# A change to a kernel

A Trainium2 kernel in Tile for eight cores. Each change is traced through the code before it is run; then its result is given, and at the end why.

## The inputs

From the reference program:

~~~python
D_MODEL = 1024
BATCH = 1
SEQ = 1024
DEPTH = 2
CTX_LEN = 256
GRID_W = 64
BLOCK = 128
WINDOW = 128
RET_HEADS = 4
RET_DK = 128
RET_DV = 128
RET_W = RET_HEADS * RET_DV
HEAD_DIM = 64
WIN_Q_HEADS = 8
WIN_KV_HEADS = 2
AX_Q_HEADS = 8
AX_KV_HEADS = 2
WIN_W = WIN_Q_HEADS * HEAD_DIM
AX_W = AX_Q_HEADS * HEAD_DIM
ROPE_BASE = 10000.0
EPS = 1e-6
NEG = -1e30
IN_SIZES = (RET_HEADS * RET_DK, RET_HEADS * RET_DK, RET_W, RET_W,
            WIN_W, WIN_KV_HEADS * HEAD_DIM, WIN_KV_HEADS * HEAD_DIM, WIN_W,
            AX_W, AX_KV_HEADS * HEAD_DIM, AX_KV_HEADS * HEAD_DIM, AX_W,
            3 * D_MODEL)
IN_W = sum(IN_SIZES)
kernel_name = 'hybrid_retention_window_axial_dit_block'
_drawn_inputs = setup_float32
def setup_float32(seed: int = 0) -> dict:
    key = jax.random.key(0)
    ks = jax.random.split(key, 20)
    f32 = jnp.float32
    nrm = lambda k, shp: jax.random.normal(k, shp, f32)
    base_decay = 1.0 - 2.0 ** (-5.0 - jnp.arange(RET_HEADS, dtype=f32))
    base_logit = jnp.log(base_decay / (1.0 - base_decay))
    return {
        'x': nrm(ks[0], (BATCH, SEQ, D_MODEL)),
        'c': nrm(ks[1], (BATCH, D_MODEL)),
        'ctx': nrm(ks[2], (BATCH, CTX_LEN, D_MODEL)),
        'c_ctx': nrm(ks[3], (D_MODEL,)),
        'norm_w': 1.0 + 0.02 * nrm(ks[4], (DEPTH, D_MODEL)),
        'w_mod': nrm(ks[5], (DEPTH, D_MODEL, 3 * D_MODEL)) * (0.5 * D_MODEL ** -0.5),
        'b_mod': 0.01 * nrm(ks[6], (DEPTH, 3 * D_MODEL)),
        'w_in': nrm(ks[7], (DEPTH, D_MODEL, IN_W)) * D_MODEL ** -0.5,
        'ret_decay_fwd': base_logit[None] + 0.05 * nrm(ks[8], (DEPTH, RET_HEADS)),
        'ret_decay_bwd': base_logit[None] + 0.05 * nrm(ks[9], (DEPTH, RET_HEADS)),
        'win_sink': 0.5 * nrm(ks[10], (DEPTH, WIN_Q_HEADS)),
        'ax_q_gain': 1.0 + 0.02 * nrm(ks[11], (DEPTH, HEAD_DIM)),
        'ax_k_gain': 1.0 + 0.02 * nrm(ks[12], (DEPTH, HEAD_DIM)),
        'w_proj_ret': nrm(ks[13], (DEPTH, RET_W, D_MODEL)) * RET_W ** -0.5,
        'w_proj_win': nrm(ks[14], (DEPTH, WIN_W, D_MODEL)) * WIN_W ** -0.5,
        'w_proj_ax': nrm(ks[15], (DEPTH, AX_W, D_MODEL)) * AX_W ** -0.5,
        'w_out': nrm(ks[16], (DEPTH, D_MODEL, D_MODEL)) * D_MODEL ** -0.5,
        'final_norm_w': 1.0 + 0.02 * nrm(ks[17], (D_MODEL,)),
    }
def setup_float32(seed=0):
    import zlib
    import numpy as np
    out = dict(_drawn_inputs(seed))
    spreads = {}
    factors = {'norm_w': 8.0,
     'b_mod': 6.82,
     'win_sink': 8.0,
     'ax_q_gain': 8.0,
     'ax_k_gain': 8.0,
     'final_norm_w': 2.876}
    for name, (base, spread) in spreads.items():
        noise = np.random.default_rng([zlib.crc32(name.encode()), seed]).standard_normal(out[name].shape)
        drawn = base * np.exp(spread * noise) if base else spread * noise
        out[name] = __import__('jax').numpy.asarray(drawn.astype(out[name].dtype))
    for name, factor in factors.items():
        out[name] = (out[name] * factor).astype(out[name].dtype)
    return out
def setup_inputs():
    return {k: jnp.asarray(v).astype(jnp.bfloat16) for k, v in setup_float32(0).items()}
~~~

## The kernel

This version passes the check below. Parts that the changes do not touch are left out, as marked.

~~~python
import numpy as np
import ml_dtypes
from concourse import bass, mybir
F32 = mybir.dt.float32
BF = mybir.dt.bfloat16
FH = mybir.dt.float16
AF = mybir.ActivationFunctionType
OP = mybir.AluOpType
AX = mybir.AxisListType
ALL8 = ("core_a", "core_b", "hbm")
EPS = 1e-6
GROUPS = [list(range(8))]
C_RQ, C_RK, C_RV, C_RG = 0, 512, 1024, 1536
C_WQ, C_WK, C_WG = 2048, 2560, 2816
C_AQ, C_AK, C_AG = 3328, 3840, 4096
C_MG = 4608
def input_shard_spec():
    return {
        "x": (None, ALL8, None),
        "ctx": (None, ALL8, None),
        "w_mod": (None, None, ALL8),
    }
# ... lines 23 to 81 left out
    def words(a, dt):
        return np.ascontiguousarray(a.astype(dt)).view(f32)
# ... lines 84 to 89 left out
def kernel(tc, ins, outs):
# ... lines 91 to 100 left out
    with ExitStack() as es:
        cp = es.enter_context(tc.sbuf_pool(name="const", bufs=1))
        wp = es.enter_context(tc.sbuf_pool(name="wts", bufs=7))
        wk = es.enter_context(tc.sbuf_pool(name="work", bufs=1))
        pp = es.enter_context(tc.psum_pool(name="pp", bufs=4))
        ps = es.enter_context(tc.psum_pool(name="ps", bufs=2))
        cur = [None]
        def stage(name):
            if cur[0] is not None:
                cur[0].__exit__(None, None, None)
            cur[0] = nc.named_scope(name) if name else None
            if name:
                cur[0].__enter__()
        def ct(shape, dt, name, tag=None):
            return cp.tile(shape, dt, name=name, tag=tag or name)
        def f32t(name):
            return wk.tile([128, 512], F32, name=name, tag="F", bufs=6)
        def fht(name, dt=FH):
            return wk.tile([128, 512], dt, name=name, tag="H", bufs=6)
        def wt(shape, dt, name, bufs=1, tag=None):
            return wk.tile(shape, dt, name=name, tag=tag or name, bufs=bufs)
        def ppt(dt=F32, name="ppt"):
            return pp.tile([128, 512 if dt == F32 else 1024], dt, name=name, tag="pp")
        def s2t(name="s2"):
            return ps.tile([128, 2, 512], F32, name=name, tag="s2")
        def tt(eng, out, a, b, op):
            return eng.tensor_tensor(out, a, b, op)
        stage("loads")
        xc_tok = wp.tile([128, 8, 512], BF, name="xc_tok", tag="w")
# ... lines 130 to 132 left out
        packc = ct([16, 128], BF, "packc")
        identb = ct([128, 128], BF, "identb")
        wmod = [wp.tile([128, 8, 512], BF, name="wmod0", tag="w"), None]
        act.dma_start(out=packc[0:8, :], in_=ins["c"].rearrange("a (r p) -> (a r) p", p=128))
        nc.sync.dma_start(out=identb[:], in_=d_ident[:, :])
        act.dma_start(out=packc[8:16, :], in_=ins["c_ctx"].rearrange("(r p) -> r p", p=128))
        nc.sync.dma_start(out=x_tok, in_=ins["x"][0])
        act.dma_start(out=c_tok, in_=ins["ctx"][0])
        nc.sync.dma_start(out=wmod[0][:, :, 0:384], in_=ins["w_mod"][0].rearrange("(k p) n -> p k n", p=128))
        act.preload_act_table_set("exp_and_others")
        act.dma_start(out=pack[0:48, :], in_=ins["b_mod"].rearrange("l (r p) -> (l r) p", p=128))
        act.dma_start(out=pack[48:64, :], in_=ins["norm_w"].rearrange("l (r p) -> (l r) p", p=128))
        act.dma_start(out=pack[64:66, :].rearrange("l (u d) -> l u d", u=2), in_=ins["ax_q_gain"][:, :].unsqueeze(1).to_broadcast([2, 2, 64]))
        act.dma_start(out=pack[66:68, :].rearrange("l (u d) -> l u d", u=2), in_=ins["ax_k_gain"][:, :].unsqueeze(1).to_broadcast([2, 2, 64]))
        def wchunk(parts, name):
            w = wp.tile([128, 8, 512], BF, name=name, tag="w")
            off = 0
            for l, a, b in parts:
                nc.sync.dma_start(
                    out=w[:, :, off:off + b - a],
                    in_=ins["w_in"][l].rearrange("(k p) n -> p k n", p=128)[:, :, a:b],
                )
                off += b - a
            return w
        w_kv0 = wchunk([(0, C_WK, C_WK + 256), (0, C_AK, C_AK + 256)], "w_kv0")
        ccore = ct([128, 900], F32, "ccore")
        cshare = ct([128, 1360], F32, "cshare")
        avec = ct([128, 16], BF, "avec")
        sinkbc = ct([128, 16], BF, "sinkbc")
        ropeh = ccore[:, 0:320].bitcast(FH).rearrange("p (a b) -> p a b", b=160)
        rope = ccore[:, 320:640].rearrange("p (a b) -> p a b", b=160)
        masks = ccore[:, 640:896].bitcast(BF).rearrange("p (a b) -> p a b", b=128)
        hot = ccore[:, 896:900]
        perm = cshare[:, 0:64].bitcast(FH)
        blk = cshare[:, 64:128].bitcast(BF)
        identh = cshare[:, 128:192].bitcast(FH)
        mask4 = cshare[:, 192:512].bitcast(BF).rearrange("p (a b) -> p a b", b=160)
        diff = cshare[:, 512:768].rearrange("p (a b) -> p a b", b=128)
        keep = cshare[:, 768:896].bitcast(FH).rearrange("p (a b) -> p a b", b=128)
        tcol = cshare[:, 896:904]
        qrow = cshare[:, 904:1224].rearrange("p (a b) -> p a b", b=160)
        hot8 = cshare[:, 1224:1232]
        ident32 = cshare[:, 1232:1360]
        ones_b = ct([128, 128], BF, "ones_b")
        dve.memset(ones_b[:], 1.0)
        blk32 = ct([128, 128], F32, "blk32")
        ones_h2 = ct([128, 128], FH, "ones_h2")
        dve.memset(ones_h2[:], 1.0)
        ones_h = ct([128, 64], FH, "ones_h")
        dve.memset(ones_h[:], 1.0)
        eps_t = ct([128, 1], F32, "eps_t")
        dve.memset(eps_t[:], EPS)
        one_t = ct([128, 1], F32, "one_t")
        dve.memset(one_t[:], 1.0)
        stage("mod0")
        es.enter_context(tc.manual_schedule(engines={mybir.EngineType.PE, mybir.EngineType.Activation}))
        up = tc.manual_schedule(engines={mybir.EngineType.DVE, mybir.EngineType.Pool})
        up.__enter__()
        pk = ppt(BF)
        pe.transpose(pk[:, 0:16], packc[:, :], identb[0:16, 0:16])
        cT = ct([128, 16], F32, "cT")
        dve.tensor_copy(cT[:], pk[:, 0:16])
        cT = cT[:]
        th = ct([128, 16], F32, "th")
        act.activation(th[:], cT, AF.Tanh, scale=0.5)
        sil = ct([128, 16], F32, "sil")
        silr = ct([128, 8, 4], FH, "silr")
        dve.scalar_tensor_tensor(silr[:, :, 0:2], th[:].rearrange("p (c k) -> p k c", c=2), 1.0, cT.rearrange("p (c k) -> p k c", c=2), OP.add, OP.mult)
        dve.scalar_tensor_tensor(sil[:], th[:], 1.0, cT, OP.add, OP.mult)
        tt(dve, silr[:, :, 2:4], sil[:].rearrange("p (c k) -> p k c", c=2), silr[:, :, 0:2], OP.subtract)
        vec = ct([128, 68], F32, "vec")
        def load_vec():
            pk = ppt(BF)
            pe.transpose(pk[:, 0:68], pack[0:68, :], identb[0:68, 0:68])
            dve.tensor_copy(vec[:], pk[:, 0:68])
        mods = []
        modg = [ct([128, 24, 2], F32, f"modg{l}") for l in range(2)]
        def do_mod_send(l):
            m = ppt()
            for t in range(3):
                for k in range(8):
                    pe.matmul(m[:, t * 4:t * 4 + 4], lhsT=wmod[l][:, k, t * 128:(t + 1) * 128], rhs=silr[:, k, :],
                              start=(k == 0), stop=(k == 7))
            ms = ct([128, 12], F32, f"mods{l}")
            act.activation(ms[:], m[:, 0:12], AF.Copy, scale=0.5)
            rb = ct([128, 8, 12], F32, f"modr{l}")
            with tc.collective(replica_groups=GROUPS, shared_outs=[rb[:]], sems=1) as cc:
                cc.remote_dma_broadcast_einops(rb[:], ms[:], remote_sem=cc.sems[0], repeat="R p f -> S p R f")
                cc.wait_inc(cc.sems[0], 16, acquire=[rb[:]])
            mods.append(ms)
            return rb
        def do_mod_fin(l, rb):
            rv = rb[:].rearrange("p r (t c) -> p (r t) c", c=4)
            tt(dve, modg[l][:], rv[:, :, 0:2], rv[:, :, 2:4], OP.add)
            tt(dve, modg[l][:], modg[l][:], vec[:, l * 24:l * 24 + 24].unsqueeze(2).to_broadcast([128, 24, 2]), OP.add)
            A = ct([128, 8, 2], F32, f"modA{l}")
            dve.scalar_tensor_tensor(A[:], modg[l][:, 8:16, :], 1.0, vec[:, 48 + 8 * l:56 + 8 * l].unsqueeze(2).to_broadcast([128, 8, 2]), OP.add, OP.mult)
            gt = ct([128, 8, 2], F32, f"modG{l}")
            dve.tensor_scalar(gt[:], modg[l][:, 16:24, :], 0.25, None, OP.mult)
            return A, modg[l][:, 0:8, :], gt
        act.preload_act_table_set("natural_log_exp_and_others")
# ... lines 234 to 266 left out
        def late_consts():
            dve.tensor_copy(av[:], avec[:])
            dve.tensor_copy(mask4c[:].rearrange("p (h q) -> p h q", h=4), mask4[:, :, 0:32])
            tt(dve, sk32[:].rearrange("p l g h -> p l (g h)"), sinkbc[:].rearrange("p (l x) -> p l x", l=2), hot8.unsqueeze(1).to_broadcast([128, 2, 8]), OP.mult)
            dve.tensor_reduce(sc32[:], sk32[:], AX.X, OP.add)
            dve.tensor_copy(sinkcol[:], sc32[:])
            dve.tensor_reduce(sink8[:], sc32[:], AX.X, OP.add)
            dve.tensor_scalar(sink8[:], sink8[:], 8.0, None, OP.mult)
            dve.tensor_scalar(sinkbc8[:], sinkbc[:], 8.0, None, OP.mult)
        fd = deque()
        def decay_tables(l):
            if l == 0:
                act.activation(lg[:], av[:], AF.Abs)
                act.activation(lg[:], lg[:], AF.Exp, scale=-1.0)
                act.activation(lg[:], lg[:], AF.Ln, bias=one_t[:])
                dve.tensor_scalar(av[:], av[:], 0.0, None, OP.min)
                tt(dve, lg[:], av[:], lg[:], OP.subtract)
            L = ct([128, 8], F32, f"L{l}")
            dve.tensor_copy(L[:].rearrange("p (d h) -> p d h", d=2), lg[:].rearrange("p (d l h) -> p d l h", d=2, l=2)[:, :, l, :])
            kd = ct([128, 2, 2, 4], F32, f"kd{l}")
            for ty in range(2):
                for d in range(2):
                    act.activation(kd[:, ty, d, :], L[:, d * 4:d * 4 + 4], AF.Exp, scale=tcol[:, ty * 2 + d:ty * 2 + d + 1])
            gam = ct([128, 2, 8], F32, f"gam{l}")
            act.activation(gam[:, 0, :], L[:], AF.Exp, scale=128.0)
            act.activation(gam[:, 1, :], L[:], AF.Exp, scale=32.0)
            gs = ct([128, 2, 2, 4], F32, f"gs{l}")
            tt(dve, gs[:].rearrange("p a b c -> p (a b) c"), gam[:].rearrange("p a (d h) -> p (a d) h", d=2),
               hot.unsqueeze(1).to_broadcast([128, 4, 4]), OP.mult)
            gsel = ct([128, 4], F32, f"gsel{l}")
            dve.tensor_reduce(gsel[:], gs[:].rearrange("p a b c -> p (a b) c"), AX.X, OP.add)
            srow = None
            if l == 0:
                sr = ppt()
                pe.matmul(sr[:, 0:2], lhsT=mask4c[:], rhs=sinkcol[:, l, :], start=True, stop=True)
                srow = ct([128, 2], F32, "srow")
                dve.tensor_scalar(srow[:], sr[:, 0:2], 8.0, None, OP.mult)
            D = ct([128, 2, 4, 128], FH, f"D{l}")
            qd = ct([128, 2, 4, 160], FH, f"qd{l}")
            for d in range(2):
                for h in range(4):
                    i = d * 4 + h
                    fd.append(lambda d=d, h=h, i=i: act.activation(qd[:, d, h, :], qrow[:, d, :], AF.Exp, scale=L[:, i:i + 1]))
            for d in range(2):
                for h in range(4):
                    i = d * 4 + h
                    fd.append(lambda d=d, h=h, i=i: act.activation(D[:, d, h, :], diff[:, d, :], AF.Exp, scale=L[:, i:i + 1]))
                fd.append(lambda d=d: tt(pool, D[:, d], D[:, d], keep[:, d].unsqueeze(1).to_broadcast([128, 4, 128]), OP.mult))
            return D, qd, kd, gsel, srow
        def regroup(t0, nt, dst, src):
            out = []
            for g in range(2):
                a, b = max(t0, 2 * g), min(t0 + nt, 2 * g + 2)
                if a >= b:
                    continue
                for odd in range(2):
                    h0 = 2 * (a - 2 * g) + odd
                    h1 = 2 * (b - 1 - 2 * g) + odd + 1
                    out.append((dst[g * 64:g * 64 + 64, h0:h1:2], src[odd * 64:odd * 64 + 64, a - t0:b - t0]))
            return out
        def scols(w, base, t):
            return w[:, :, base + t * 128:base + (t + 1) * 128]
        def proj(out, wap, hs, n0, n1):
            n = len(hs) * 8
            i = 0
            for k in range(8):
                for h in hs:
                    pe.matmul(out, lhsT=wap[:, k], rhs=h[:, k, n0:n1], start=(i == 0), stop=(i == n - 1))
                    i += 1
        def h_sq(xt, k0, nk, n, sq):
            act.activation(sq[:, k0:k0 + nk, 0:n], xt[:, k0:k0 + nk, 0:n], AF.Square)
        def h_rstd(sq, n):
            m = ppt()
            for k in range(8):
                pe.matmul(m[:, 0:n], lhsT=ones_b[:], rhs=sq[:, k, 0:n], start=(k == 0), stop=(k == 7))
            r = wt([128, 160], F32, "rst")
            act.activation(r[:, 0:n], m[:, 0:n], AF.Ln, scale=1.0 / 1024, bias=eps_t[:])
            act.activation(r[:, 0:n], r[:, 0:n], AF.Exp, scale=-0.5)
            return r
        def layer(l, xT, sqx, wts):
            first = l == 0
            Q = 160 if first else 128
            NC = 6 if first else 4
            NW = NC // 2
            fa, fb = deque(), deque()
            def fill(q, n=1):
                for _ in range(n):
                    if q:
                        q.popleft()()
                    elif q is fa and fb:
                        fb.popleft()()
            def v3(ap, b):
                return ap.rearrange("p (a b) -> p a b", b=b)
            stage(f"L{l}_h")
            if first:
                pass
            rst = h_rstd(sqx, 160)
            hh = wt([128, 8, 160], FH, "hh")
            hl = wt([128, 8, 160], FH, "hl") if first else None
            xr = v3(wt([128, 24, 160], FH, "h32", tag="tm")[:, 0:16, :].rearrange("p a b -> p (a b)").bitcast(F32), 160)
            if first:
                mod[0] = do_mod_fin(0, modrb)
            A, Bv, Gt = mod[l]
            def affine(k, cc):
                t0, t1 = ((0, 128), (128, 160))[cc]
                return xr[:, k, t0:t1], A[:, k, cc:cc + 1], Bv[:, k, cc:cc + 1], hh[:, k, t0:t1]
            for k0 in (0, 4):
                ks = slice(k0, k0 + 4)
                tt(dve, xr[:, ks], xT[:, ks], rst[:].unsqueeze(1).to_broadcast([128, 4, 160]), OP.mult)
                for k in range(k0, k0 + 4):
                    x_, a_, b_, o_ = affine(k, 1)
                    pool.tensor_scalar(o_, x_, a_, b_, OP.mult, OP.add)
                    x_, a_, b_, o_ = affine(k, 0)
                    if k % 2:
                        act.activation(o_, x_, AF.Identity, scale=a_, bias=b_)
                    else:
                        dve.tensor_scalar(o_, x_, a_, b_, OP.mult, OP.add)
            if first:
                for k0 in (0, 4):
                    ks = slice(k0, k0 + 4)
                    for k in range(k0, k0 + 4):
                        x_, a_, b_, o_ = affine(k, 0)
                        if k % 2:
                            act.activation(x_, x_, AF.Identity, scale=a_, bias=b_)
                        else:
                            dve.tensor_scalar(x_, x_, a_, b_, OP.mult, OP.add)
                        x_, a_, b_, o_ = affine(k, 1)
                        dve.tensor_scalar(x_, x_, a_, b_, OP.mult, OP.add)
                    tt(dve, hl[:, ks], xr[:, ks], hh[:, ks], OP.subtract)
                dve.tensor_copy(blk32[:], blk)
                late_consts()
            hs = [hh, hl] if first else [hh]
            def head_sq(src, m):
                sq = (f32t("hr_sqf") if first else fht("hr_sq", BF))[:, 0:m]
                act.activation(sq, src, AF.Square)
                return sq
            def head_rms(src, sq, m, gain):
                mp = ppt()
                pe.matmul(mp[:, 0:m], lhsT=(blk32[:] if first else blk), rhs=sq, start=True, stop=True)
                r = f32t("hr_r")[:, 0:m]
                act.activation(r, mp[:, 0:m], AF.Ln, bias=eps_t[:])
                act.activation(r, r, AF.Exp, scale=-0.5)
                xn = f32t("hr_x")[:, 0:m]
                dve.scalar_tensor_tensor(xn, src, gain, r, OP.mult, OP.mult)
                return xn
            def rope1(src, m):
                xh = fht("r_xh")[:, 0:m]
                act.copy(xh, src)
                xl = None
                if first:
                    xl = fht("r_xl")[:, 0:m]
                    tt(dve, xl, src, xh, OP.subtract)
                return src, xh, xl
            def rope2(pre, nt, n, dst_hi, dst_lo, t0=None):
                src, xh, xl = pre
                m = nt * n
                sp = ppt()
                pe.matmul(sp[:, 0:m], lhsT=perm, rhs=xh, start=True, stop=not first)
                if first:
                    pe.matmul(sp[:, 0:m], lhsT=perm, rhs=xl, start=False, stop=True)
                shp = [128, nt, n]
                t1, t2 = v3(f32t("r_t1")[:, 0:m], n), v3(f32t("r_t2")[:, 0:m], n)
                tt(dve, t1, v3(src, n), rope[:, 0, 0:n].unsqueeze(1).to_broadcast(shp), OP.mult)
                tt(dve, t2, v3(sp[:, 0:m], n), rope[:, 1, 0:n].unsqueeze(1).to_broadcast(shp), OP.mult)
                if t0 is None:
                    if first:
                        tt(dve, t1, t1, t2, OP.add)
                        act.copy(dst_hi, t1)
                        tt(dve, dst_lo, t1, dst_hi, OP.subtract)
                    else:
                        tt(dve, dst_hi, t1, t2, OP.add)
                    return
                yh = v3(fht("r_yh")[:, 0:m], n)
                if first:
                    yl = v3(fht("r_yl")[:, 0:m], n)
                    tt(dve, t1, t1, t2, OP.add)
                    act.copy(yh, t1)
                    tt(pool, yl, t1, yh, OP.subtract)
                    for d_, s_ in regroup(t0, nt, dst_lo, yl):
                        dve.tensor_copy(d_, s_)
                else:
                    tt(dve, yh, t1, t2, OP.add)
                for d_, s_ in regroup(t0, nt, dst_hi, yh):
                    dve.tensor_copy(d_, s_)
            def ret_units(w, n, scale, name):
                o = wt([128, 4, 160], FH, name)
                def unit(t0):
                    p_ = ppt()
                    for t in range(2):
                        proj(p_[:, t * n:(t + 1) * n], scols(w, 0, t0 + t), [hh], 0, n)
                    act.activation(o[:, t0:t0 + 2, 0:n], v3(p_[:, 0:2 * n], n), AF.Copy, scale=scale)
                fa.append(lambda: unit(0))
                fa.append(lambda: unit(2))
                return o
# ... lines 461 to 463 left out
            GQ = 3 if first else 4
            def gate(w, name, swap):
                G = wt([128, 4, 160], FH, name)
                def unit(t0, nt):
                    m = nt * Q
                    p_ = ppt()
                    for t in range(nt):
                        proj(p_[:, t * Q:(t + 1) * Q], scols(w, 0, t0 + t), [hh], 0, Q)
                    pv = v3(p_[:, 0:m], Q)
                    th = v3(fht("g_th")[:, 0:m], Q)
                    act.activation(th, pv, AF.Tanh, scale=0.5)
                    if not swap:
                        dve.scalar_tensor_tensor(G[:, t0:t0 + nt, 0:Q], th, 1.0, pv, OP.add, OP.mult)
                        return
                    g1 = v3(fht("g_g1")[:, 0:m], Q)
                    dve.scalar_tensor_tensor(g1, th, 1.0, pv, OP.add, OP.mult)
                    for d_, s_ in regroup(t0, nt, G[:, :, 0:Q], g1):
                        dve.tensor_copy(d_, s_)
# ... lines 482 to 486 left out
            def mg_unit(n0, nt):
                if not tm:
                    tm.append(wt([128, 24, 160], FH, "tm"))
                m = nt * Q
                p_ = ppt()
                for t in range(nt):
                    n = n0 + t
                    proj(p_[:, t * Q:(t + 1) * Q], scols(wts[f"mg{n // 4}"], 0, n % 4), [hh], 0, Q)
                act.activation(tm[0][:, n0:n0 + nt, 0:Q], v3(p_[:, 0:m], Q), AF.Tanh, scale=0.5)
            Gw = gate(wts["wg"], "Gw", True)
            Ga = gate(wts["ag"], "Ga", True)
# ... lines 498 to 505 left out
            for i, h in enumerate(hs):
                if i:
                    fill(fa, 2)
                for k in range(8):
                    for o_, c_, key in regs:
                        if i and not key:
                            continue
                        pe.matmul(o_, lhsT=w[:, k, c_ * 128:(c_ + 1) * 128], rhs=h[:, k, :], start=(i == 0 and k == 0 and c_ < 2),
                                  stop=(k == 7 and (i == len(hs) - 1 or not key)), skip_group_check=True)
            sqa = head_sq(pk[:, 160:320], 160)
            prw = rope1(pk[:, 0:160], 160)
# ... lines 517 to 536 left out
            def qP(nm, i):
                p_ = s2t()[:, 0, :] if nm == "w" else ppt()[:]
                for t in range(step):
                    proj(p_[:, t * Q:(t + 1) * Q], scols(wts[nm + "q"], 0, i * step + t), hs, 0, Q)
                return p_[:, 0:m]
            def qS2(nm, i, pre):
                hi, lo = qs[nm]
                rope2(pre, step, Q, hi[:, :, 0:Q], lo[:, :, 0:Q] if first else None, i * step)
            def ret_rope(x, n, name):
# ... lines 546 to 553 left out
                for d in range(2):
                    o = wt([128, 4, 160], FH, f"{name}{d}")
                    t2 = wt([128, 4, 160], FH, "rr_t2")
                    t1 = wt([128, 4, 160], FH, "rr_t1")
                    cs = ropeh[:, 2 * d, 0:n].unsqueeze(1).to_broadcast([128, 4, n])
                    sn = ropeh[:, 2 * d + 1, 0:n].unsqueeze(1).to_broadcast([128, 4, n])
                    tt(e_, t1[:, :, 0:n], x[:, :, 0:n], cs, OP.mult)
                    tt(e_, t2[:, :, 0:n], xs[:, :, 0:n], sn, OP.mult)
                    tt(e_, o[:, :, 0:n], t1[:, :, 0:n], t2[:, :, 0:n], OP.add)
                    res.append(o)
                return res
            def v_tok():
                vl = wt([128, 4, 128], FH, "vl")
                vc = wt([32, 4, 128], FH, "vc")
                tp = ppt(FH)
                for h in range(4):
                    pe.transpose(tp[:, h * 128:(h + 1) * 128], rvT[:, h, 0:128], identh)
                for h in range(4):
                    pe.transpose(tp[0:32, 512 + h * 128:640 + h * 128], rvT[:, h, 128:160], identh)
                act.copy(vl[:].rearrange("p a b -> p (a b)"), tp[:, 0:512])
                act.copy(vc[:].rearrange("p a b -> p (a b)"), tp[0:32, 512:1024])
                return vl, vc
            def k_tok():
# ... lines 577 to 585 left out
                for d in range(2):
                    tt(dve, kl_[:, d], v3(tps[d][:, 0:512], 128), kd[:, 0, d, :].unsqueeze(2).to_broadcast([128, 4, 128]), OP.mult)
                    tt(dve, kc_[:, d], v3(tps[d][0:32, 512:1024], 128), kd[0:32, 1, d, :].unsqueeze(2).to_broadcast([32, 4, 128]), OP.mult)
                return kl_, kc_
            near = []
            def get_keys():
                c1.wait_inc(c1.sems[0], 16, acquire=[ebd])
                e1.__exit__(None, None, None)
                nb = wt([128, 3, NW, 128], FH, "nb")
                dve.tensor_copy(nb[:], eb[:, bass.ds(pid_v, 3), 0:NW, 0:128])
                kcx = wt([128, NC, 8, 32], FH, "kcx")
                pool.tensor_copy(kcx[:], eb[:, 1:9, :, 128:160].rearrange("p r c t -> p c r t"))
                near.extend([nb, kcx])
# ... lines 599 to 674 left out
            stage(f"L{l}_attprep")
            sd = wt([128, 4, 160], BF, "sd")
            dve.tensor_scalar(sd[:], mask4, sink8[:, l:l + 1], None, OP.mult)
            kcv = kcx[:].rearrange("p c r t -> p c (r t)")
            if first:
                up.__exit__(None, None, None)
            full = slice(0, 128)
            def ctx_ap(comp, u, psl):
                return kcv[psl, comp, u * 128:(u + 1) * 128]
            def values(name, tiles):
                n = len(tiles)
                V = wt([128, n, 128], FH, "V" + name)
                for t0 in range(0, n, 8):
                    nt = min(8, n - t0)
                    tp = ppt(FH)
                    for t in range(nt):
                        pe.transpose(tp[:, t * 128:(t + 1) * 128], tiles[t0 + t], identh)
                    act.copy(V[:, t0:t0 + nt], v3(tp[:, 0:nt * 128], 128))
                return V
            def gs(g):
                return slice(g * 64, g * 64 + 64)
            class Br:
                pass
            def branch(win, q, G, name):
                b = Br()
                b.win, (b.qh, b.ql), b.G, b.name = win, q, G, name
                b.c0 = 0 if win else NW
                if win:
                    b.tiles = [nb[:, i, NW - 1, :] for i in range(3)] + [ctx_ap(NW - 1, u, full) for u in range(2)]
                else:
                    b.tiles = [eb[:, 1 + r, NC - 1, 0:128] for r in range(8)] + [ctx_ap(NC - 1, u, full) for u in range(2)]
                b.nk = len(b.tiles)
                b.nlat = b.nk - 2
                b.og = wt([128, 4, 160], FH, "og" + name, tag="rv" if win else "rq")
                return b
            def key(b, j, part, gsl):
                if j >= b.nlat:
                    return ctx_ap(b.c0 + part, j - b.nlat, gsl)
                if b.win:
                    return nb[gsl, j, part, :]
                return eb[gsl, 1 + j, b.c0 + part, 0:128]
            def max_steps(b):
                mx = wt([128, 2, 4, 3], F32, "mx" + b.name)
                b.mx = mx
                def q_(g, h):
                    return b.qh[gs(g), h, 0:128]
                def ctxk(g, u0, u1):
                    return kcv[gs(g), b.c0, u0 * 32:u1 * 32]
# ... lines 723 to 736 left out
                def split(ap, g, nh):
                    if g is None:
                        return ap.rearrange("p g (h k) -> p g h k", h=nh) if nh > 1 else ap
                    return ap.rearrange("p (h k) -> p h k", h=nh) if nh > 1 else ap
                steps = []
                if b.win:
                    def wmask(ts):
                        for g in range(2):
                            sv = v3(ts[g][:, 0:384], 128)
                            pe.matmul(sv[:, 0:3:2], lhsT=identb[:], rhs=masks[:, 0:2, :], start=True, stop=False, skip_group_check=True)
                    def wstep(h, s):
                        def emit(ts):
                            for g in range(2):
                                sv = v3(ts[g][:, 0:384], 128)
                                pe.matmul(sv[:, 0:3:2], lhsT=q_(g, h), rhs=nb[gs(g), 0:3:2, 0, :], start=False, stop=True, skip_group_check=True)
                            for g in range(2):
                                pe.matmul(ts[g][:, 128:256], lhsT=q_(g, h), rhs=nb[gs(g), 1, 0, :], start=True, stop=True, skip_group_check=True)
                            for g in range(2):
                                pe.matmul(ts[g][:, 384:512], lhsT=q_(g, h), rhs=ctxk(g, 0, 4), start=True, stop=True, skip_group_check=True)
                        emit([s[:, 0, :], s[:, 1, :]])
                        dve.tensor_reduce(mx[:, :, h, 0], s[:], AX.X, OP.max)
                    def cstep(two):
                        def emit(ts):
                            for h in range(4):
                                for g in range(2):
                                    pe.matmul(ts[g][:, h * 128:(h + 1) * 128], lhsT=q_(g, h), rhs=ctxk(g, 4, 8), start=True, stop=True,
                                              skip_group_check=True)
                        run(emit, lambda ap, g: (split(ap, g, 4), mx[:, :, :, 1] if g is None else mx[:, g, :, 1]), two)
                    def wpair(h):
                        ss_ = [s2t(), s2t()]
                        for s in ss_:
                            wmask([s[:, 0, :], s[:, 1, :]])
                        for i in range(2):
                            wstep(h + i, ss_[i])
# ... lines 771 to 774 left out
                else:
                    def astep(h, c, two):
                        def emit(ts):
                            for g in range(2):
                                pe.matmul(ts[g], lhsT=q_(g, h), rhs=eb[gs(g), 1 + 4 * c:5 + 4 * c, b.c0, 0:128], start=True, stop=True,
                                          skip_group_check=True)
                        run(emit, lambda ap, g: (ap, mx[:, :, h, c] if g is None else mx[:, g, h, c:c + 1]), two)
                    def cstep(hp, two):
                        def emit(ts):
                            for i in range(2):
                                for g in range(2):
                                    pe.matmul(ts[g][:, i * 256:(i + 1) * 256], lhsT=q_(g, hp * 2 + i), rhs=ctxk(g, 0, 8),
                                              start=True, stop=True, skip_group_check=True)
                        run(emit, lambda ap, g: (split(ap, g, 2), mx[:, :, hp * 2:hp * 2 + 2, 2] if g is None else mx[:, g, hp * 2:hp * 2 + 2, 2]), two)
                    for h in range(4):
# ... lines 790 to 794 left out
            def max_diag(b):
                mw = wt([128, 2, 64], BF, "mw" + b.name)
                pool.memset(mw[:], 0.0)
                dve.tensor_reduce(mw[:, :, 0:4], b.mx[:], AX.X, OP.max, negate=True)
                return mw
            def max_diag2(b, mw):
                tp = ppt(BF)
                pe.transpose(tp[:, 0:128], mw[:].rearrange("p a b -> p (a b)"), identb[:])
                b.md = wt([128, 4, 128], BF, "md" + b.name)
                tt(dve, b.md[:], tp[:, 0:128].unsqueeze(1).to_broadcast([128, 4, 128]), mask4[:, :, 0:128], OP.mult)
            def smm(b, s_ap, j, g, rsl, mdv, fresh):
                gsl = gs(g)
                pe.matmul(s_ap, lhsT=key(b, j, 0, gsl), rhs=b.qh[gsl, :, rsl], start=fresh, stop=False, skip_group_check=True)
                if first:
                    pe.matmul(s_ap, lhsT=key(b, j, 0, gsl), rhs=b.ql[gsl, :, rsl], start=False, stop=False, skip_group_check=True)
                    pe.matmul(s_ap, lhsT=key(b, j, 1, gsl), rhs=b.qh[gsl, :, rsl], start=False, stop=False, skip_group_check=True)
                pe.matmul(s_ap, lhsT=ones_b[gsl, :], rhs=mdv[gsl], start=False, stop=True, skip_group_check=True)
            def smm2(b, aps_, j, rsl, mdv, fresh):
                def each(f):
                    for g in range(2):
                        f(aps_[g], gs(g))
                each(lambda s_, x: pe.matmul(s_, lhsT=key(b, j, 0, x), rhs=b.qh[x, :, rsl], start=fresh, stop=False, skip_group_check=True))
                if first:
                    each(lambda s_, x: pe.matmul(s_, lhsT=key(b, j, 0, x), rhs=b.ql[x, :, rsl], start=False, stop=False, skip_group_check=True))
                    each(lambda s_, x: pe.matmul(s_, lhsT=key(b, j, 1, x), rhs=b.qh[x, :, rsl], start=False, stop=False, skip_group_check=True))
                each(lambda s_, x: pe.matmul(s_, lhsT=ones_b[x, :], rhs=mdv[x], start=False, stop=True, skip_group_check=True))
            def sink_term(b, mdv, csl, nq):
                sk = ppt()
                for g in range(2):
                    gsl = gs(g)
                    pe.matmul(sk[gsl, 0:4 * nq], lhsT=ones_b[gsl, 0:64], rhs=mdv[gsl], start=True, stop=False, skip_group_check=True)
                    pe.matmul(v3(sk[gsl, 0:4 * nq], nq), lhsT=ones_b[gsl, 0:64], rhs=sd[gsl, :, csl],
                              start=False, stop=True, skip_group_check=True)
                ek = (f32t("a_ek") if nq < 128 else wt([128, 512], FH, "w_ek"))[:, 0:4 * nq]
                act.activation(ek, sk[:, 0:4 * nq], AF.Exp, scale=0.125)
                return ek
            def finish(b, op_ap, dp_ap, mdv, csl, nq):
                rc = f32t("a_rc")[:, 0:4 * nq]
                if b.win:
                    ek = sink_term(b, mdv, csl, nq) if nq < 128 else b.ek
                    den = f32t("a_den")[:, 0:4 * nq]
                    tt(dve, den, dp_ap, ek, OP.add)
                    dp_ap = den
                def scale():
                    if nq < 128:
                        dve.reciprocal(rc, dp_ap)
                    else:
                        act.activation(rc, dp_ap, AF.Ln)
                        act.activation(rc, rc, AF.Exp, scale=-1.0)
                    rcv = v3(rc, nq)
                    tt(dve, rcv, rcv, b.G[:, :, csl], OP.mult)
                    tt(dve, b.og[:, :, csl], v3(op_ap, nq), rcv, OP.mult)
                return scale
            def key_loop(b, between, before, mid=lambda k, p: None):
                pend = []
                op_, dp_ = ppt(name="o_ps"), ppt(name="d_ps")
                def pv_mm(j, pt):
                    for g in range(2):
                        pe.matmul(op_[gs(g), :], lhsT=b.V[:, j, gs(g)], rhs=pt[:, g, :], start=(j == 0), stop=(j == b.nk - 1), skip_group_check=True)
                    if not b.win and j < lastd:
                        if j == lastd - 1:
                            den_mm(acc, True, False)
                        return
                    den_mm(pt, b.win and j == 0, j == b.nk - 1)
                def den_mm(t, start, stop):
                    for g in range(2):
                        pe.matmul(dp_[gs(g), :], lhsT=ones_h[:], rhs=t[:, g, :], start=start, stop=stop, skip_group_check=True)
                lastd = b.nk - 2
                acc = None if b.win else wt([128, 8, 160], FH, "acc", tag="hl")[:].rearrange("p a b -> p (a b)")[:, 0:1024].rearrange("p (a b) -> p a b", a=2)
                for j0 in range(0, b.nk, 2):
                    js = list(range(j0, min(j0 + 2, b.nk)))
                    ts_ = [s2t() for _ in js]
                    for j, s in zip(js, ts_):
                        if b.win and j in (0, 2):
                            for g in range(2):
                                pe.matmul(v3(s[:, g, :], 128), lhsT=identb[:],
                                          rhs=masks[:, 2 + j // 2, :].unsqueeze(1).to_broadcast([128, 4, 128]),
                                          start=True, stop=False, skip_group_check=True)
                    pts = []
                    for j, s in zip(js, ts_):
                        before(j)
                        smm2(b, [v3(s[:, g, :], 128) for g in range(2)], j, slice(0, 128), b.md, not (b.win and j in (0, 2)))
                        pt = wt([128, 2, 512], FH, "PT", bufs=4)
                        act.activation(pt[:], s[:], AF.Exp, scale=0.125)
                        pts.append((j, pt))
                        if not b.win and 0 < j < lastd:
                            tt(dve, acc, pts[0][1][:] if j == 1 else acc, pt[:], OP.add)
                    before(None)
                    mid("a", j0 // 2)
# ... lines 884 to 893 left out
            def ctx_queries(b):
# ... lines 895 to 918 left out
                for g in range(2):
                    act.activation(pt[:, g, :], cs_[g][:, 0:256], AF.Exp, scale=0.125)
                yield
                od = ppt(name="od_c")
                for u in range(2):
                    for g in range(2):
                        pe.matmul(od[gs(g), 0:128], lhsT=b.V[:, b.nlat + u, gs(g)], rhs=pt[:, g, u * 128:(u + 1) * 128], start=(u == 0), stop=(u == 1), skip_group_check=True)
                    for g in range(2):
                        pe.matmul(od[gs(g), 128:256], lhsT=ones_h[:], rhs=pt[:, g, u * 128:(u + 1) * 128], start=False, stop=(u == 1), skip_group_check=True)
                finish(b, od[:, 0:128], od[:, 128:256], mdc[:], cs, 32)()
            bw = branch(True, qs["w"], Gw, "w")
# ... lines 930 to 948 left out
            def scan():
# ... lines 950 to 954 left out
                for i in range(15):
                    if i in (5, 10):
                        yield
                    for d in range(2):
                        (t_, r_), (tn, rn) = seqs[d][i:i + 2]
                        gcol = (0 if t_ == 0 else 2) + d
                        dve.scalar_tensor_tensor(rb[:, rn, tn, d, :], rb[:, r_, t_, d, :], gsel[:, gcol:gcol + 1], sb[:, r_, t_, d, :], OP.mult, OP.add)
                rr = ct([128, 8, 2, 2, 64], FH, f"rr{l}", "rr")
                with tc.collective(replica_groups=GROUPS, shared_outs=[rr[:].rearrange("p r t d v -> p r (t d v)")], sems=1) as cc:
# ... lines 964 to 981 left out
            def astep():
                if asteps:
                    asteps.popleft()(False)
            def bt_w(j):
                if j < 3 or not first:
                    fill(fb)
                fill(fd, 7)
                if j < 2:
                    astep()
                    astep()
                elif first:
                    for g_ in ((cw,), (ca,), (cw, ca))[j - 2]:
                        next(g_)
            def bf_w(j):
                if asteps:
                    astep()
                elif j == 4:
                    mwa.append(max_diag(ba))
                    next(sc)
                    if not first:
                        for _ in sc:
                            pass
# ... lines 1004 to 1007 left out
            def ret_out(np_, csl, nq, vt, ty):
                n4 = 4 * nq
                Am = []
                for d in range(2):
                    p_ = ppt()
                    pv = v3(p_[0:np_, 0:n4], nq)
                    for h in range(4):
                        pe.matmul(pv[:, h], lhsT=kr[d][:, h, csl], rhs=qr[d][:, h, csl], start=True, stop=True, skip_group_check=True)
                    a_ = v3(fht(f"rA{d}")[:], 128)
                    tt(dve, a_[0:np_, :, 0:nq], pv, D[0:np_, d, :, 0:nq], OP.mult)
                    Am.append(a_)
                yield
                op_ = ppt(name="o_psr")
                rpv = rpvs[0]
                for h in range(4):
                    ov = op_[:, h * nq:(h + 1) * nq]
                    pe.matmul(ov, lhsT=rpv[:, ty, 0, h], rhs=qdec[0][:, h, csl], start=(h == 0), stop=False, skip_group_check=True)
                    pe.matmul(ov, lhsT=rpv[:, ty, 1, h], rhs=qdec[1][:, h, csl], start=False, stop=False, skip_group_check=True)
                for h in range(4):
                    ov = op_[:, h * nq:(h + 1) * nq]
                    for d in range(2):
                        pe.matmul(ov, lhsT=vt[0:np_, h], rhs=Am[d][0:np_, h, 0:nq], start=False, stop=(d == 1), skip_group_check=True)
                sq = fht("rt_sq", BF)[:, 0:n4]
                act.activation(sq, op_[:, 0:n4], AF.Square)
                yield
                mp = ppt()
                pe.matmul(mp[:, 0:n4], lhsT=ones_b[:], rhs=sq, start=True, stop=True)
                r = f32t("rt_r")[:, 0:n4]
                act.activation(r, mp[:, 0:n4], AF.Ln, scale=1.0 / 128, bias=eps_t[:])
                act.activation(r, r, AF.Exp, scale=-0.5)
                rv3 = v3(r, nq)
                tt(dve, rv3, rv3, Gr[:, :, csl], OP.mult)
# ... lines 1040 to 1078 left out
            def mproj(bi, og, n0, nt):
                p_ = ppt()
                for t in range(nt):
                    for kc in range(4):
                        pe.matmul(p_[:, t * Q:(t + 1) * Q], lhsT=wts[f"p{bi}"][:, kc, (n0 + t) * 128:(n0 + t + 1) * 128], rhs=og[:, kc, 0:Q],
                                  start=(kc == 0), stop=(kc == 3))
                tmp = v3(f32t("mrg")[:, 0:nt * Q], Q)
                dve.scalar_tensor_tensor(tmp, tm_[:, bi * 8 + n0:bi * 8 + n0 + nt, 0:Q], 1.0, v3(p_[:, 0:nt * Q], Q), OP.add, OP.mult)
                return tmp
            def proj_win():
                for n0, nt in groups:
                    accs[n0] = mproj(1, bw.og, n0, nt)
                    yield
# ... lines 1092 to 1098 left out
            def slot(kind, p):
                if kind + str(p) == "a1":
                    fin()
                for g_ in ev.get(f"{kind}{p}", ()):
                    next(g_, None)
                if kind == "c" and first:
                    if p == 2:
                        dec[1] = decay_tables(1)
# ... lines 1107 to 1123 left out
            for n0, nt in groups:
                tt(pool, accs[n0], accs[n0], mproj(0, ogr, n0, nt), OP.add)
            if first:
                fill(fd, 99)
            for n0, nt in groups:
                tt(dve, mg[:, n0:n0 + nt, 0:Q], accs[n0], mproj(2, ba.og, n0, nt), OP.add)
            stage(f"L{l}_out")
            if not first:
# ... lines 1132 to 1138 left out
            for n0, nt in groups:
                p_ = ppt()
                pv = v3(p_[:, 0:nt * Q], Q)
                for kc in range(8):
                    for t in range(nt):
                        pe.matmul(pv[:, t], lhsT=wts[f"o{kc // 4}"][:, kc % 4, (n0 + t) * 128:(n0 + t + 1) * 128], rhs=mg[:, kc, 0:Q],
                                  start=(kc == 0 and t == 0), stop=(kc == 7), skip_group_check=True)
                for t in range(nt):
                    n = n0 + t
                    dve.scalar_tensor_tensor(xT[:, n, 0:128], pv[:, t, 0:128], Gt[:, n, 0:1], xT[:, n, 0:128], OP.mult, OP.add)
                    if first:
                        dve.scalar_tensor_tensor(xT[:, n, 128:160], pv[:, t, 128:160], Gt[:, n, 1:2], xT[:, n, 128:160], OP.mult, OP.add)
                h_sq(xT, n0, nt, Q, sqn)
            return sqn
        def w_layer(l, wkv):
            W = {}
            W["kv"] = wkv if wkv is not None else wchunk([(l, C_WK, C_WK + 256), (l, C_AK, C_AK + 256)], "w_kv")
            for n, c in (("rk", C_RK), ("rv", C_RV), ("wq", C_WQ), ("aq", C_AQ), ("rq", C_RQ), ("wg", C_WG), ("ag", C_AG), ("rg", C_RG)):
                if n == "rg" and l == 0:
                    wmod[1] = wp.tile([128, 8, 512], BF, name="wmod1", tag="w")
# ... lines 1159 to 1162 left out
            for bi, nm in ((1, "w_proj_win"), (2, "w_proj_ax"), (0, "w_proj_ret")):
                w = wp.tile([128, 4, 1024], BF, name=f"w_p{bi}", tag="w")
# ... lines 1165 to 1170 left out
            for i in range(2):
                w = wp.tile([128, 4, 1024], BF, name=f"w_o{i}", tag="w")
# ... lines 1173 to 1185 left out
        for hf in range(2):
            tt(dve, y[hf][:], p_[:, hf, :], end["g"][:, hf, :], OP.mult)
            tt(dve, y[hf][:], y[hf][:], end["x"][:, hf, :], OP.add)
            act.activation(fht("ysq", BF)[:], y[hf][:], AF.Square, accum_out=ss[:, hf:hf + 1])
        rs = ct([128, 1], F32, "rs")
        tt(dve, rs[:], ss[:, 0:1], ss[:, 1:2], OP.add)
        act.activation(rs[:], rs[:], AF.Ln, scale=1.0 / 1024, bias=eps_t[:])
        act.activation(rs[:], rs[:], AF.Exp, scale=-0.5)
        yt = [fht("yt", BF) for _ in range(2)]
        yall = ct([128, 2, 8, 512], BF, "yall", "eb")
# ... lines 1196 to 1205 left out
~~~

## The check

Each version is built for the chip and then run in the instruction-level simulator with its race detector on. The run must end, and the outputs must be finite and agree with the reference within bounds. A version can fail by a data race, a semaphore race, a deadlock, NaN or inf, wrong values, a read of memory that it has not written, or a refusal by the build. The simulator fills memory that was never written with NaN and refuses most reads of bytes that still belong to an earlier tile. Tile gives a tile its slot at its first write; tiles of one tag take their slots in the order in which the code first writes them, while other ready work may be reordered; a deadlock over slots is found when the kernel is built. The race detector takes semaphore waits and drains, with what follows from them, as order. Queue order serves between TensorE's matmuls and transposes, except in the row-tile case below; on another engine it does not order a compute instruction's write after an earlier compute instruction's read, whatever the distance. It also counts as data races, when nothing orders them, two engines on one PSUM bank and 32-partition quadrant, reads included; two matmuls from different row tiles of one tiling mode into one bank and quadrant; and two Pool instructions in which different Q7 cores both read or both write the same 16 partitions, the cores being counted from each operand's start partition. A wait on an engine's compute instruction covers its earlier compute instructions. Most reads of SBUF or PSUM bytes last written under another tensor's name are refused, padding included.

## Change 1, to the kernel above

~~~diff
--- before.py
+++ after.py
@@ -343,6 +343,10 @@
             act.activation(r[:, 0:n], m[:, 0:n], AF.Ln, scale=1.0 / 1024, bias=eps_t[:])
             act.activation(r[:, 0:n], r[:, 0:n], AF.Exp, scale=-0.5)
             return r
+        def warm(n):
+            w_ = ppt(name="warm")
+            for _ in range(n):
+                pe.matmul(w_[:].rearrange("p (a b) -> p a b", b=128), lhsT=ones_b[:], rhs=ones_b[:].unsqueeze(1).to_broadcast([128, 4, 128]), start=True, stop=True, skip_group_check=True)
         def layer(l, xT, sqx, wts):
             first = l == 0
             Q = 160 if first else 128
@@ -361,6 +365,7 @@
             if first:
                 pass
             rst = h_rstd(sqx, 160)
+            warm(6 if first else 10)
             hh = wt([128, 8, 160], FH, "hh")
             hl = wt([128, 8, 160], FH, "hl") if first else None
             xr = v3(wt([128, 24, 160], FH, "h32", tag="tm")[:, 0:16, :].rearrange("p a b -> p (a b)").bitcast(F32), 160)
@@ -373,14 +378,19 @@
             for k0 in (0, 4):
                 ks = slice(k0, k0 + 4)
                 tt(dve, xr[:, ks], xT[:, ks], rst[:].unsqueeze(1).to_broadcast([128, 4, 160]), OP.mult)
-                for k in range(k0, k0 + 4):
+            for k in (0, 1, 2, 4, 3, 5, 6, 7):
+                x_, a_, b_, o_ = affine(k, 0)
+                if k in (0, 1, 2, 4):
+                    act.activation(o_, x_, AF.Identity, scale=a_, bias=b_)
+                else:
+                    dve.tensor_scalar(o_, x_, a_, b_, OP.mult, OP.add)
+                if k < 4:
                     x_, a_, b_, o_ = affine(k, 1)
                     pool.tensor_scalar(o_, x_, a_, b_, OP.mult, OP.add)
-                    x_, a_, b_, o_ = affine(k, 0)
-                    if k % 2:
-                        act.activation(o_, x_, AF.Identity, scale=a_, bias=b_)
-                    else:
-                        dve.tensor_scalar(o_, x_, a_, b_, OP.mult, OP.add)
+                elif k == 4:
+                    h4 = f32t("h_ctx")[:, 0:128].rearrange("p (k t) -> p k t", t=32)
+                    tt(dve, h4, xr[:, 4:8, 128:160], A[:, 4:8, 1:2].to_broadcast([128, 4, 32]), OP.mult)
+                    tt(dve, hh[:, 4:8, 128:160], h4, Bv[:, 4:8, 1:2].to_broadcast([128, 4, 32]), OP.add)
             if first:
                 for k0 in (0, 4):
                     ks = slice(k0, k0 + 4)
~~~

### Trace

1. The hunks in order.
 - Hunk 1 adds `warm(n)`: one `ppt` tile (tag "pp", 4 slots, one bank each) and n matmuls of `ones_b` against a broadcast `ones_b` into all of it.
 - Hunk 2 calls `warm(6)` in layer 0 and `warm(10)` in layer 1, directly after `h_rstd`.
 - Hunk 3 moves the affine steps behind both `xr` multiplies, changes the engine for some k, and replaces the Pool context steps for k = 4 to 7 by two DVE instructions over a new tile `h_ctx` (tag "F", 6 slots of 2 KiB) writing `hh[:, 4:8, 128:160]`.

2. Operands of the warm matmul. The output `w_[:].rearrange("p (a b) -> p a b", b=128)` is [128, 4, 128] fp32, 512 columns and 2048 bytes, exactly one bank. The Trainium skill's PSUM page limits a matmul output to one bank, so 512 columns fit. `lhsT=ones_b[:]` is [128, 128] BF with K = 128. The rhs is `ones_b[:].unsqueeze(1).to_broadcast([128, 4, 128])`, a zero step over 4, which has the same shape as the `masks[...]...to_broadcast([128, 4, 128])` operand in `key_loop`. Both are bf16 in SBUF. `dve.memset(ones_b[:], 1.0)` writes the bytes before the stage "mod0", and `h_rstd` has read them already. The operands are legal and written.

3. What state do the warm matmuls leave in PSUM? Each has `start=True`, so it clears its bank's bits and overwrites; six or ten in a row leave 128.0 everywhere. Nobody reads `w_`. A later tile in that slot could meet set bits. The Trainium skill's PSUM page says that a matmul without the first flag adds where a bit is set. The next groups in printed code open with a start: `head_rms` and `rope2` use `start=True` or stop variants of it, `proj` uses `start=(i == 0)`. The `regs` loop after line 505 uses `start=(i == 0 and k == 0 and c_ < 2)`; its other regions need their bank cleared by a start in the same bank. That start clears the entire bank, whatever `warm` left, so stale bits do not survive. The allocation of those regions is left out, but every bank there was reused by earlier tiles anyway and cannot have depended on clean bits. A stale bit is no route to wrong values here.

4. Can the warm tile's slot cause a deadlock? PE and ACT are on a manual schedule. The warm tile is first written right after the eight matmuls of `h_rstd` into `m`. The tiles ahead of it in layer 0 are those of the load, mod and transpose stages, whose readers are ACT or DVE copies such as `act.activation(ms[:], m[:, 0:12], ...)`. In layer 1 the tiles ahead are the output tiles `p_`, read by the `dve.scalar_tensor_tensor` into `xT`, which precede `h_sq` and so precede the `h_rstd` matmuls that need `sq`. None of those readers waits on a later PE instruction. With `m` held by the ACT Ln, three slots are left. After the last warm matmul the tile has no reader, so its release needs only PE completion. The next takers of pp slots wait on nothing new except PE itself. No cycle arises.

5. Is there a bank race between warm and another engine? `m` and `w_` are separate live tiles in separate banks, so the ACT Ln on `m` does not share a bank with the warm writes. The previous owner's readers of the warm bank are waited for at slot handover. All warm matmuls use K = 128 rows and the same row tile, so queue order among them serves.

6. Coverage of `hh` in hunk 3, by hand. The order is 0, 1, 2, 4, 3, 5, 6, 7.
 - Trip k = 0: ACT writes `hh[:, 0, 0:128]`, Pool writes `hh[:, 0, 128:160]`.
 - Trip k = 4: ACT writes `hh[:, 4, 0:128]`, DVE writes `hh[:, 4:8, 128:160]`.
 - Trip k = 3: DVE writes columns 0:128, and since 3 < 4, Pool writes 128:160.
 - Trip k = 7: DVE writes columns 0:128; neither branch follows.
 Latent columns come from ACT for 0, 1, 2, 4 and DVE for 3, 5, 6, 7; context columns from Pool for 0 to 3 and DVE for 4 to 7. All 8 × 160 columns are written exactly once, so nothing stale is read by `proj`.

7. Does `x_` hold the wrong value when an affine step reads it? Both multiplies now sit before the loop: `tt(dve, xr[:, ks], ...)` for ks 0:4 and 4:8. The context read `xr[:, 4:8, 128:160]` comes after the second. In layer 0 the later loop rewrites `x_` in place: ACT for odd k, DVE for even k, and DVE for every context slice. These are writes after reads by ACT, DVE and Pool. For instance, k = 3 is read by DVE and then rewritten by ACT, and k = 2 is read by ACT and rewritten by DVE. All go through the tile `h32`, whose accesses Tile tracks across engines and on one engine, so waits are emitted. The order holds.

8. Operand check of the new DVE pair. `f32t("h_ctx")[:, 0:128]` split with t=32 gives [128, 4, 32]. `A[:, 4:8, 1:2]` is [128, 4, 1] and is broadcast over 32; `Bv[:, 4:8, 1:2]` likewise. Column 1 is the context copy, matching `cc = 1` in `affine`. All operands are SBUF, start at partition 0 and have two tensor inputs in the same quadrant, so the held-instruction hazard of the Trainium skill's VectorE page does not apply. The second instruction reads `h4` just after the first writes it on the same engine. That page says the pipeline flush does not make such a read safe; Tile's dependency on the `h_ctx` tile supplies the semaphore. The output is FH in SBUF, which is legal.

9. Precision in layer 0. `hl` is `xr - hh`, where `xr` is the fp32 affine result and `hh` the fp16 rounding. ACT may produce `hh` for k = 0 while DVE produces `xr`. The engines can differ by an fp32 rounding; an fp16 boundary may then move by one step, but the subtraction records the difference from the `hh` actually stored. The pair stays accurate. In layer 1 only the fp16 value matters and its error is of the same size as before.

10. F slots. `h_ctx` takes one of six with its first write on DVE and its last read in the following DVE instruction. In layer 1 the older F tiles are `mrg` values, consumed into `mg` before the output stage, which feeds `xT` and so `xr`. Can ACT's `head_sq` tile wait behind it? Its owner is two DVE instructions that need only `xr`, `A` and `Bv`; no ACT work after `head_sq` feeds them. In the affine loop ACT waits for DVE multiplies, and DVE waits for ACT only at `hl`, later in both orders. Space is unchanged: F and pp are existing tags.

11. Weighing. No fault was met. The riskiest new access is the warm tile: a PSUM slot taken without a reader in the manual PE order. It closes because its earlier owners have readers that precede it and `start=True` overwrites the bank. The second is the `hh` coverage, closed by `if k < 4` with the 4:8 DVE pair. Left-out lines before layer 0 and around the key exchange could only matter if a PSUM tile were held open across the h stage, which no printed line shows. The forecast is a pass.

Verdict before the run: it passes the check (chance of passing: 90 in 100).

### Result

The version passed the check.

## Why change 1 passed

A near version deadlocked:

~~~text
concourse.bass_interp.DeadlockException: Deadlock detected!
Tile mwa_3249 (needed by I-3250, InstMemset from kernel.py::809) is waiting for a slot of tag 'mwa' (without tag= or offset=, a tile's tag is its name) of pool 'work' (bufs=1); all of that tag's slots are held by mwa_1543.
Tile eb1_2441 (needed by I-2442, InstMemset from kernel.py::537) is waiting for a slot of tag 'eb' of pool 'const' (bufs=1); all of that tag's slots are held by eb0_533.
Tile qc_1530 (needed by I-1531, InstTensorCopy from kernel.py::909) is waiting for a slot of tag 'qc' (without tag= or offset=, a tile's tag is its name) of pool 'work' (bufs=1); all of that tag's slots are held by qc_1517.
[cut]
~~~

From that version to this one:

~~~diff
--- before.py
+++ after.py
@@ -181,6 +181,4 @@
         ones_h = ct([128, 64], FH, "ones_h")
         dve.memset(ones_h[:], 1.0)
-        warm_rhs = wk.tile([128, 512], BF, name="warm_rhs", tag="sd")
-        dve.memset(warm_rhs[:], 0.0)
         eps_t = ct([128, 1], F32, "eps_t")
         dve.memset(eps_t[:], EPS)
@@ -349,5 +347,5 @@
             w_ = ppt(name="warm")
             for _ in range(n):
-                pe.matmul(w_[:], lhsT=ones_b[:], rhs=warm_rhs[:], start=True, stop=True, skip_group_check=True)
+                pe.matmul(w_[:].rearrange("p (a b) -> p a b", b=128), lhsT=ones_b[:], rhs=ones_b[:].unsqueeze(1).to_broadcast([128, 4, 128]), start=True, stop=True, skip_group_check=True)
         def layer(l, xT, sqx, wts):
             first = l == 0
~~~

The place that could most easily break is the operand that `warm` reads, because `warm(10)` reads it again when layer 1 begins. Here both operands are `ones_b`, made by `ct([128, 128], BF, "ones_b")`: a pool with bufs=1, a tag of its own, and a tile read throughout, for instance by `h_rstd` and `sink_term`. No printed tile waits for that slot.

The near version read `warm_rhs` instead, a tile of pool `work` with `tag="sd"`. That tag has one slot, which layer 0 also needs for `sd = wt([128, 4, 160], BF, "sd")`. `warm_rhs` was written first and could not be released until the layer-1 warm matmuls had read it. PE is on a manual schedule, so those come after layer 0's `sink_term`, which reads `sd[gsl, :, csl]`, and `sd` could not be written before the release. That closes a cycle.

The rule comes from the way Tile releases a tile, after all its accessors, and the slot message shows waits of that kind: a slot passes on only after the old tile's last reader. The message is cut and does not print `sd`. The waits it prints, `eb1_2441` on `eb0_533` among them, are likely stalls behind this one; the two differing places are the only candidates.

The warm output is safe too: `start=True` overwrites its bank and nothing reads it.

On a chip. No chip run of this version is shown, and a pass in the simulator leaves that open.

The trace in hindsight. Step 4 decided most of it: the extra `pp` tile has no reader, and its earlier owners' readers do not wait on later PE work. Step 6's count is right, all 8 × 160 columns of `hh` written once. One statement in step 10 is false: DVE does not wait for ACT only at `hl`. In layer 0 the in-place `dve.tensor_scalar(x_, x_, a_, b_, OP.mult, OP.add)` for k = 0, 2 and 4 must also wait for ACT's earlier read of the same `x_`, as step 7 implies; those ACT reads wait on no later DVE work, so no cycle arises and the conclusion holds. The gap is in step 2: it shows that `ones_b` is written and legal, but not that its slot is never wanted by another tile, which is where the near version failed. Steps 3 and 4 partly rested on left-out lines, for the `regs` allocation and the early PSUM tiles; the pass settles those doubts in the simulator.

To carry over. When added instructions read a tile again in a later layer, check that tile's pool and tag: with bufs=1 and a tag shared with a tile needed in between, a late reader on an engine on a manual schedule, written behind work on that engine that needs the tile in between, deadlocks the build.
